# A change to a kernel

A Trainium2 kernel in Tile. Each change is traced through the code before it is run; then its result is given, and at the end why.

## The inputs

From the reference program:

~~~python
D_MODEL = 1024
BATCH = 1
SEQ = 2048
DEPTH = 2
GRID_W = 64
CTX_LEN = 256
D_MIX = D_MODEL
W_F = D_MIX // 4
W_ATT = D_MIX // 4
W_CONV = D_MIX // 4
W_POOL = D_MIX // 4
HEAD_DIM = 64
N_HEADS = W_ATT // HEAD_DIM
N_KV_HEADS = N_HEADS // 2
GQA = N_HEADS // N_KV_HEADS
KV_DIM = N_KV_HEADS * HEAD_DIM
ATT_SCALE = HEAD_DIM ** -0.5
ROPE_FREQS = HEAD_DIM // 4
ROPE_THETA = 10000.0
Q_BLOCK = 128
F_HEADS = 4
F_DIM = W_F // F_HEADS
CONV_W = 3
POOL_WINDOWS = (2, 4, 8, 16)
POOL_DIM = W_POOL // len(POOL_WINDOWS)
EPS = 1e-6
SPLIT_WIDTHS = (W_ATT, KV_DIM, KV_DIM, W_ATT, W_F, W_F, W_CONV, W_CONV, W_CONV, W_CONV, W_POOL, W_POOL)
D_IN = sum(SPLIT_WIDTHS)
kernel_name = "hymba_style_parallel_hybrid_dit"
_drawn_inputs = setup_inputs
def setup_inputs(seed: int = 0) -> dict:
    key = jax.random.key(seed)
    ks = jax.random.split(key, 20)
    f32 = jnp.float32
    nrm = lambda k, shape: jax.random.normal(k, shape, f32)
    return {
        "x": nrm(ks[0], (BATCH, SEQ, D_MODEL)),
        "c": nrm(ks[1], (BATCH, D_MODEL)),
        "ctx": nrm(ks[2], (BATCH, CTX_LEN, D_MODEL)),
        "c_ctx": nrm(ks[3], (D_MODEL,)),
        "w_mod": nrm(ks[4], (DEPTH, D_MODEL, 3 * D_MODEL)) * (0.5 * D_MODEL ** -0.5),
        "b_mod": nrm(ks[5], (DEPTH, 3 * D_MODEL)) * 0.02,
        "norm_g": 1.0 + 0.05 * nrm(ks[6], (DEPTH, D_MODEL)),
        "w_in": nrm(ks[7], (DEPTH, D_MODEL, D_IN)) * D_MODEL ** -0.5,
        "q_gain": 1.0 + 0.05 * nrm(ks[8], (DEPTH, HEAD_DIM)),
        "k_gain": 1.0 + 0.05 * nrm(ks[9], (DEPTH, HEAD_DIM)),
        "w_fourier": nrm(ks[10], (DEPTH, W_F, W_F)) * W_F ** -0.5,
        "conv_w": nrm(ks[11], (DEPTH, CONV_W, W_CONV)) * CONV_W ** -0.5,
        "conv_b": nrm(ks[12], (DEPTH, W_CONV)) * 0.02,
        "pool_w": nrm(ks[13], (DEPTH, len(POOL_WINDOWS), POOL_DIM, POOL_DIM)) * POOL_DIM ** -0.5,
        "pool_scale": 1.0 + 0.1 * nrm(ks[14], (DEPTH, W_POOL)),
        "w_out": nrm(ks[15], (DEPTH, D_MIX, D_MODEL)) * D_MIX ** -0.5,
    }
def setup_inputs(seed=0):
    import zlib
    import numpy as np
    out = dict(_drawn_inputs(seed))
    spreads = {}
    factors = {'ctx': 8.0,
     'c_ctx': 8.0,
     'b_mod': 2.788,
     'q_gain': 8.0,
     'k_gain': 8.0,
     'conv_b': 8.0,
     'pool_scale': 4.677}
    for name, (base, spread) in spreads.items():
        noise = np.random.default_rng([zlib.crc32(name.encode()), seed]).standard_normal(out[name].shape)
        drawn = base * np.exp(spread * noise) if base else spread * noise
        out[name] = __import__('jax').numpy.asarray(drawn.astype(out[name].dtype))
    for name, factor in factors.items():
        out[name] = (out[name] * factor).astype(out[name].dtype)
    return out
~~~

## The kernel

This version passes the check below. Parts that the changes do not touch are left out, as marked.

~~~python
import math
from contextlib import ExitStack
import numpy as np
import concourse.bass as bass
import concourse.tile as tile
from concourse import bass_isa, mybir
from concourse._compat import with_exitstack
F32 = mybir.dt.float32
F32R = mybir.dt.float32r
F16 = mybir.dt.float16
BF16 = mybir.dt.bfloat16
ACTF = mybir.ActivationFunctionType
# ... lines 13 to 16 left out
DEPTH = 2
D = 1024
KC = 8
NCTX = 256
SEQ = 2048
G = NCTX + SEQ
EPS = 1e-6
BLK = [(0, 256)] + [(256 + 512 * i, 512) for i in range(4)]
# ... lines 25 to 28 left out
R_C, R_L, L_ROWS = 0, 16, 42
R_G, R_BM, R_CW, R_CB, R_PS = 0, 8, 32, 38, 40
QW = 194
LOGIT = 4096.0
PSHIFT = 13.0 * math.log(2.0)
MROW = 2.0 ** 15
TINY = 1e-30
@with_exitstack
def hybrid_kernel(ctx: ExitStack, tc: tile.TileContext, T, out):
    nc = tc.nc
    PE, ACT, DVE, POOL, SP = nc.tensor, nc.scalar, nc.vector, nc.gpsimd, nc.sync
    def pool(name, bufs=1, **kw):
        return ctx.enter_context(tc.tile_pool(name=name, bufs=bufs, **kw))
    const = pool("const")
    slot = pool("slot", 26)
# ... lines 44 to 50 stand in the diff
        def bank(dt=F32):
            i[0] += 1
            tag = tags[i[0] % len(tags)]
            return banks[tag].tile([128, 2048 // mybir.dt.size(dt)], dt, tag=tag, name=tag)
        return bank
    st_bank, mx_bank, pv_bank, fl_bank = (ring(t) for t in ("st", "mx", "pv", "fl"))
    tok_bank, aux_bank, gate_bank = ring("st", "pv"), ring("mx", "fl"), ring("st", "fl")
    def big(shape, dt, name):
        return slot.tile(shape, dt, tag="s", name=name)
    def wst(shape, dt, name):
        return wst_p.tile(shape, dt, tag="wst", name=name)
    mixd = tc.dram_tile([8, 128, G], F32, name="mixd")
    zd = tc.dram_tile([8, 128, G], F32, name="zd")
    qd = tc.dram_tile([18, 128, 4, 192], F16, name="qd")
# ... lines 65 to 71 stand in the diff
    vrow = big([nvec, 128], F32, "vrow")
    SP.dma_start(out=vrow, in_=T["vecs"])
    id16 = const.tile([128, 128], F16, name="id16")
    DVE.tensor_copy(out=id16, in_=id32)
    nh = const.tile([128, 8], F32, name="nh")
    POOL.memset(nh, -0.5)
    ones = const.tile([128, 128], F32, name="ones")
    POOL.memset(ones, 1.0)
    vec = const.tile([128, nvec], F32, name="vec")
    pst = st_bank()
    PE.transpose(out=pst[:, 0:nvec], in_=vrow, identity=id32[0:nvec, 0:nvec])
    DVE.tensor_copy(out=vec, in_=pst[:, 0:nvec])
    sc32 = const.tile([128, KC, 2], F32, name="sc32")
    ACT.activation(out=sc32.rearrange("p k s -> p s k"), in_=vec[:, 0:16].rearrange("p (s k) -> p s k", s=2), func=ACTF.Silu)
    sc = const.tile([128, KC, 4], F32R, name="sc")
    ACT.copy(out=sc[:, :, 0:2], in_=sc32)
    DVE.tensor_tensor(out=sc[:, :, 2:4], in0=sc32, in1=sc[:, :, 0:2].bitcast(F32), op=ALU.subtract)
    gain = const.tile([128, DEPTH, 4, 64], F32, name="gain")
# ... lines 90 to 92 left out
    def col(L, r, n=1):
        o = R_L + L * L_ROWS + r
        return vec[:, o:o + n]
    def absmax(src, name="am"):
        mx = sm.tile([128, 1], F32, tag="mx", name="mx")
        DVE.tensor_reduce(out=mx, in_=src, axis=AX.X, op=ALU.max, apply_absolute_value=True)
        am = sm.tile([128, 1], F32, tag="am", name=name)
        POOL.partition_all_reduce(am, mx, 128, RED.absmax)
        return am
    def scales(am, top, tag):
        inv = sm.tile([128, 1], F32, tag=tag + "i", name=tag + "i")
        DVE.tensor_scalar(out=inv, in0=am, scalar1=TINY, scalar2=1.0 / top, op0=ALU.max, op1=ALU.mult)
        s = sm.tile([128, 1], F32, tag=tag + "s", name=tag + "s")
        DVE.reciprocal(s, inv)
        return s, inv
    def split_scaled(src, s, hi, lo):
        ACT.activation(out=hi, in_=src, func=ACTF.Copy, scale=s)
        DVE.scalar_tensor_tensor(out=lo, in0=src, scalar=s, in1=hi, op0=ALU.mult, op1=ALU.subtract)
    modT = {}
    def modulate(L, c, bank, tp, wide=256):
# ... lines 113 to 118 stand in the diff
            for j in range(2):
                k = 2 * i + j
                for f in range(0, 512, wide):
                    a = slice(f, f + wide)
                    hi = tp.tile([128, wide], F32R, tag="hi", name="wmh")
# ... lines 124 to 132 stand in the diff
        for j in range(4):
            PE.transpose(out=pt[:, j, :], in_=row[:, j * 128:(j + 1) * 128], identity=id32[0:4, 0:4])
        m = modT[L][:, 4 * c:4 * c + 4, :]
        DVE.tensor_tensor(out=m, in0=pt[:, :, 0:2], in1=col(L, R_BM + 4 * c, 4).unsqueeze(2).to_broadcast([128, 4, 2]), op=ALU.add)
        DVE.tensor_tensor(out=m, in0=pt[:, :, 2:4], in1=m, op=ALU.add)
    aff = {}
    def affine(L):
        m = modT[L]
        ab = mod_p.tile([128, 2, KC, 2], F32, tag="ab", name="ab")
        t = sm.tile([128, KC, 2], F32, tag="abt", name="abt")
        DVE.scalar_tensor_tensor(out=ab[:, 0], in0=m[:, 8:16, :], scalar=1.0,
                                 in1=col(L, R_G, 8).unsqueeze(2).to_broadcast([128, KC, 2]), op0=ALU.add, op1=ALU.mult)
        u = sm.tile([128, KC, 2], F32, tag="abu", name="abu")
        DVE.scalar_tensor_tensor(out=t, in0=ab[:, 0], scalar=-1.0, in1=ab[:, 0], op0=ALU.mult, op1=ALU.max)
        DVE.scalar_tensor_tensor(out=u, in0=m[:, 0:8, :], scalar=-1.0, in1=m[:, 0:8, :], op0=ALU.mult, op1=ALU.max)
        DVE.scalar_tensor_tensor(out=t, in0=t, scalar=32.0, in1=u, op0=ALU.mult, op1=ALU.add)
        am = absmax(t.rearrange("p k s -> p (k s)"))
        inv = mod_p.tile([128, 1], F32, tag="invh", name="invh")
        DVE.tensor_scalar(out=inv, in0=am, scalar1=TINY, scalar2=2.0 ** -14, op0=ALU.max, op1=ALU.mult)
        s = sm.tile([128, 1], F32, tag="sh", name="sh")
        DVE.reciprocal(s, inv)
        DVE.tensor_scalar(out=ab[:, 0], in0=ab[:, 0], scalar1=s, scalar2=None, op0=ALU.mult)
        DVE.tensor_scalar(out=ab[:, 1], in0=m[:, 0:8, :], scalar1=s, scalar2=None, op0=ALU.mult)
        aff[L] = (ab, inv)
    hT = {}
    def alloc_h(b):
        n = BLK[b][1]
        per = 2048 // n
        hT[b] = [[big([128, per, n], F16, f"h{b}{part}{i}") for i in range(KC // per)] for part in range(2)]
    def h_ap(b, part, k, t0, n, nk=1):
        per = 2048 // BLK[b][1]
        t = hT[b][part][k // per]
        return t[:, k % per, t0:t0 + n] if nk == 1 else t[:, k % per:k % per + nk, t0:t0 + n]
    def rms_scale(ss, n, count, tag):
        ms = sm.tile([128, 8], F32, tag=tag, name=tag)[:, 0:n]
        POOL.tensor_scalar(out=ms, in0=ss, scalar1=1.0 / count, scalar2=EPS, op0=ALU.mult, op1=ALU.add)
        POOL.tensor_tensor(out=ms, in0=ms, in1=nh[:, 0:n], op=ALU.pow)
        return ms
    def prep_tile(L, b, t, xt, tmp, psum):
        ab, _ = aff[L]
        s = 1 if b == 0 else 0
        xn = tmp.tile([128, D], F32, tag="xn", name="xn")
# ... lines 175 to 184 stand in the diff
                k = 4 * half + j
                PE.transpose(out=pt[:, j * 128:(j + 1) * 128], in_=xn[:, k * 128:(k + 1) * 128], identity=id32)
            h32 = tmp.tile([128, 4, 128], F32, tag="h32", name="h32")
            for j in range(4):
                k = 4 * half + j
                DVE.tensor_scalar(out=h32[:, j, :], in0=pt[:, j * 128:(j + 1) * 128], scalar1=ab[:, 0, k, s:s + 1],
                                  scalar2=ab[:, 1, k, s:s + 1], op0=ALU.mult, op1=ALU.add)
            hi = h_ap(b, 0, 4 * half, t * 128, 128, 4)
            ACT.copy(out=hi, in_=h32)
            POOL.tensor_tensor(out=h_ap(b, 1, 4 * half, t * 128, 128, 4), in0=h32, in1=hi, op=ALU.subtract)
    def load_w(L, g):
        st = wst([128, 1024], F32, "wst")
        SP.dma_start(out=st, in_=T["w_in"][L, g])
        am = absmax(st)
        s, m = scales(am, 2.0 ** 14, "w")
        w = wsp_p.tile([128, 2, KC, 128], F16, tag="w", name="w")
        split_scaled(st, s, w[:, 0].rearrange("p k f -> p (k f)"), w[:, 1].rearrange("p k f -> p (k f)"))
        inv = wsp_p.tile([128, 1], F32, tag="winv", name="winv")
        DVE.tensor_tensor(out=inv, in0=m, in1=aff[L][1], op=ALU.mult)
        return w, inv
    PASSES = ((0, 0), (1, 0), (0, 1))
    def feat_major(w, b, bank):
        n = BLK[b][1]
        ps = bank()[:, 0:n]
        for k in range(KC):
            for i, (wp, hp) in enumerate(PASSES):
                PE.matmul(out=ps, lhsT=w[:, wp, k, :], rhs=h_ap(b, hp, k, 0, n),
                          start=(k == 0 and i == 0), stop=(k == KC - 1 and i == 2))
            if k % 2:
                yield n
        return ps
    def tok_major(w, b):
        nt = BLK[b][1] // 128
        ps = tok_bank()[:, 0:nt * 128].rearrange("p (t f) -> p t f", f=128)
        for t in range(nt):
            for k in range(KC):
                for i, (wp, hp) in enumerate(PASSES):
                    PE.matmul(out=ps[:, t, :], lhsT=h_ap(b, hp, k, t * 128, 128), rhs=w[:, wp, k, :],
                              start=(k == 0 and i == 0), stop=(k == KC - 1 and i == 2))
# ... lines 224 to 227 left out
        DVE.tensor_reduce(out=stat[L][0][:, c:c + 1], in_=o, axis=AX.X, op=ALU.max, apply_absolute_value=True)
# ... lines 229 to 231 left out
    def token_groups(L, tp):
        mxs = mod_p.tile([128, 80], F32, tag="mxs", name="mxs")
        POOL.memset(mxs, 0.0)
        zms = mod_p.tile([128, 16], F32, tag="zms", name="zms")
        POOL.memset(zms, 0.0)
        vms = mod_p.tile([128, 8], F32, tag="vms", name="vms")
        POOL.memset(vms, 0.0)
# ... lines 239 to 241 left out
        def fourier_in(j, w, b):
            g0, n = BLK[b]
            ps = tok_major(w[0], b)
            u = buf("u")[:, 0:n].rearrange("p (t f) -> p t f", f=128)
            ACT.activation(out=u, in_=ps, func=ACTF.Copy, scale=w[1])
            SP.dma_start(out=ud[j, g0 // 128:(g0 + n) // 128].rearrange("t p f -> p t f"), in_=u)
        def values(w, b):
            g0, n = BLK[b]
            ps = tok_major(w[0], b)
            v = buf("vr")[:, 0:n]
            ACT.activation(out=v.rearrange("p (t f) -> p t f", f=128), in_=ps, func=ACTF.Copy, scale=w[1])
            DVE.tensor_reduce(out=vms[:, b:b + 1], in_=v, axis=AX.X, op=ALU.max, apply_absolute_value=True)
            SP.dma_start(out=vd[g0 // 128:(g0 + n) // 128].rearrange("t p f -> p t f"), in_=v.rearrange("p (t f) -> p t f", f=128))
        gm = sm.tile([128, 1], F32, tag="gm", name="gm")
        DVE.tensor_reduce(out=gm, in_=gain[:, L, 0, :], axis=AX.X, op=ALU.max, apply_absolute_value=True)
        gi = sm.tile([128, 1], F32, tag="gi", name="gi")
        DVE.tensor_scalar(out=gi, in0=gm, scalar1=TINY, scalar2=8.0 / 2.0 ** 14, op0=ALU.max, op1=ALU.mult)
        gs = sm.tile([128, 1], F32, tag="gs", name="gs")
        DVE.reciprocal(gs, gi)
        gk = sm.tile([128, 1], F32, tag="gk", name="gk")
        DVE.tensor_scalar(out=gk, in0=gm, scalar1=TINY, scalar2=LOGIT / 2.0 ** 14, op0=ALU.max, op1=ALU.mult)
        gq = tp.tile([128, 4, 64], F32, tag="gq", name="gq")
        DVE.tensor_scalar(out=gq[:, 0:2], in0=gain[:, L, 0:2], scalar1=gs, scalar2=None, op0=ALU.mult)
        DVE.tensor_scalar(out=gq[:, 2:4], in0=gain[:, L, 2:4], scalar1=gk, scalar2=None, op0=ALU.mult)
        def rope_table(b, key):
            i = 2 if key else 0
            if b == 0:
                return gq[:, i].unsqueeze(1).to_broadcast([128, 2, 64]), None
            tb = tp.tile([128, 2, 4, 64], F32, tag="rope", name="rope")
            t0 = (BLK[b][0] - NCTX) // 128
            SP.dma_start(out=tb, in_=T["k_rope"][:, :, t0:t0 + 4, :])
            for a in range(2):
                POOL.tensor_tensor(out=tb[:, a], in0=tb[:, a], in1=gq[:, i + a].unsqueeze(1).to_broadcast([128, 4, 64]), op=ALU.mult)
            return tb[:, 0], tb[:, 1]
        def heads(g, w, b, table):
            g0, n = BLK[b]
# ... lines 278 to 281 left out
            ACT.activation(out=sq.rearrange("p (t f) -> p t f", f=128), in_=ps, func=ACTF.Square, scale=w[1])
            ss = sm.tile([128, 8], F32, tag="ssq", name="ssq")[:, 0:2 * nt]
# ... lines 284 to 318 left out
        def block(b):
            on = b in layer_blocks(L)
            if on:
                for j in range(2):
                    fourier_in(j, wu[j], b)
            heads(K0, wk, b, rope_table(b, True))
            values(wv, b)
            if on:
                table = rope_table(b, False)
                for j in range(2):
                    heads(Q0 + j, wq[j], b, table)
        return block
    def gate_groups(L, tp):
        for row, g in enumerate((ZF, ZF + 1, ZA, ZA + 1, ZC, ZC + 1, ZP, ZP + 1)):
            wz, iz = load_w(L, g)
            for b in layer_blocks(L):
                g0, n = BLK[b]
                ps = yield from feat_major(wz, b, gate_bank)
                z = tp.tile([128, 512], F32, tag="z", name="z")[:, 0:n]
                ACT.activation(out=z, in_=ps, func=ACTF.Silu, scale=iz)
                if row in (Z_A, Z_A + 1):
                    c = stat[L][3]
                    DVE.tensor_reduce(out=stat[L][2][:, c:c + 1], in_=z, axis=AX.X, op=ALU.max, apply_absolute_value=True)
                    stat[L][3] += 1
                SP.dma_start(out=zd[row, :, g0:g0 + n], in_=z)
    def local_groups(L, tp):
        blocks = layer_blocks(L)
# ... lines 346 to 349 left out
        def halo(t, prev, b, w):
# ... lines 351 to 357 left out
            if last and w == 16:
                POOL.memset(t[:, 16 + n:24 + n], 0.0)
        for j in range(2):
# ... lines 361 to 364 left out
            for b in blocks:
                g0, n = BLK[b]
                first, last = ends(b)
                pt, pb = tb, bb
                lo = 0 if first else -8
                hi = n if last else n - 8
                w = hi - lo
                z = ebuf("zc")[:, 0:w]
                SP.dma_start(out=z, in_=zd[Z_C + j, :, g0 + lo:g0 + hi])
                ps = yield from feat_major(wc, b, fl_bank)
                c_sb = ebuf("c_sb")
                ACT.activation(out=c_sb[:, 0:n], in_=ps, func=ACTF.Copy, scale=ic)
                ps = yield from feat_major(wh, b, fl_bank)
# ... lines 378 to 380 left out
                ps = yield from feat_major(wb, b, fl_bank)
                bb = ebuf("bb")
                ACT.activation(out=bb[:, 8:8 + n], in_=ps, func=ACTF.Copy, scale=ib)
                halo(bb, pb, b, 8)
                y = ebuf("y")[:, 0:w]
                c0 = 16 + lo
                POOL.tensor_scalar(out=y, in0=tb[:, c0:c0 + w], scalar1=col(L, R_CW + 2 + j), scalar2=col(L, R_CB + j),
                                   op0=ALU.mult, op1=ALU.add)
                DVE.scalar_tensor_tensor(out=y, in0=tb[:, c0 - 1:c0 - 1 + w], scalar=col(L, R_CW + j), in1=y, op0=ALU.mult, op1=ALU.add)
                DVE.scalar_tensor_tensor(out=y, in0=tb[:, c0 + 1:c0 + 1 + w], scalar=col(L, R_CW + 4 + j), in1=y, op0=ALU.mult, op1=ALU.add)
                POOL.tensor_tensor(out=y, in0=y, in1=bb[:, 8 + lo:8 + hi], op=ALU.mult)
                POOL.tensor_tensor(out=y, in0=y, in1=z, op=ALU.mult)
                track(L, y)
                SP.dma_start(out=mixd[MO_C + j, :, g0 + lo:g0 + hi], in_=y)
        for j in range(2):
            wu, iu = load_w(L, UP + j)
            pw32 = tp.tile([128, 128], F32, tag="pw32", name="pw32")
            POOL.memset(pw32, 0.0)
            for i in range(2):
                SP.dma_start(out=pw32[64 * i:64 * i + 64, 64 * i:64 * i + 64], in_=T["pool_w"][L, 2 * j + i])
            pw = tp.tile([128, 2, 128], F32R, tag="pw", name="pw")
            ACT.copy(out=pw[:, 0], in_=pw32)
            DVE.tensor_tensor(out=pw[:, 1], in0=pw32, in1=pw[:, 0].bitcast(F32), op=ALU.subtract)
            ub = None
            for b in blocks:
                g0, n = BLK[b]
                first, last = ends(b)
                pu = ub
                lo = 0 if first else -8
                hi = n if last else n - 8
                w = hi - lo
                z = ebuf("zp")[:, 0:w]
                SP.dma_start(out=z, in_=zd[Z_P + j, :, g0 + lo:g0 + hi])
                ps = yield from feat_major(wu, b, fl_bank)
                ub = ebuf("ub")
                ACT.activation(out=ub[:, 16:16 + n], in_=ps, func=ACTF.Copy, scale=iu)
                halo(ub, pu, b, 16)
                c0, c1 = 16 + lo, 16 + hi
                W = ebuf("W")
                def add(o, src, d, a, e, p0=0, p1=128):
                    POOL.tensor_tensor(out=o[p0:p1, a:e], in0=src[p0:p1, a - d[0]:e - d[0]], in1=src[p0:p1, a + d[1]:e + d[1]], op=ALU.add)
                A = ebuf("A")
                if j == 0:
                    add(W, ub, (1, 0), c0, c1, 0, 64)
                    add(A, ub, (1, 0), c0 - 1, c1 + 1, 64, 128)
                    add(W, A, (1, 1), c0, c1, 64, 128)
                else:
                    add(A, ub, (1, 0), c0 - 7, c1 + 7)
                    B = ebuf("B")
                    add(B, A, (1, 1), c0 - 6, c1 + 6)
                    add(W, B, (2, 2), c0, c1, 0, 64)
                    add(A, B, (2, 2), c0 - 4, c1 + 4, 64, 128)
                    add(W, A, (4, 4), c0, c1, 64, 128)
                if first:
                    POOL.tensor_tensor(out=W[:, c0:c0 + 8], in0=W[:, c0:c0 + 8], in1=edge[:, j, 0:8], op=ALU.mult)
                if last:
                    POOL.tensor_tensor(out=W[:, c1 - 8:c1], in0=W[:, c1 - 8:c1], in1=edge[:, j, 8:16], op=ALU.mult)
                DVE.scalar_tensor_tensor(out=W[:, c0:c1], in0=W[:, c0:c1], scalar=invw[:, j:j + 1], in1=ub[:, c0:c1], op0=ALU.mult, op1=ALU.subtract)
                dh = tp.tile([128, 520], F32R, tag="dh", name="dh")
                dl = tp.tile([128, 520], F32R, tag="dl", name="dl")
                ACT.copy(out=dh[:, 0:w], in_=W[:, c0:c1])
                DVE.tensor_tensor(out=dl[:, 0:w], in0=W[:, c0:c1], in1=dh[:, 0:w].bitcast(F32), op=ALU.subtract)
                o = ebuf("o")[:, 0:w]
                for a, e in ((0, min(w, 512)), (512, w)):
                    if e <= a:
                        continue
                    ps = fl_bank()[:, 0:e - a]
                    PE.matmul(out=ps, lhsT=pw[:, 0], rhs=dh[:, a:e], start=True, stop=False)
                    PE.matmul(out=ps, lhsT=pw[:, 1], rhs=dh[:, a:e], start=False, stop=False)
                    PE.matmul(out=ps, lhsT=pw[:, 0], rhs=dl[:, a:e], start=False, stop=True)
                    DVE.scalar_tensor_tensor(out=o[:, a:e], in0=ps, scalar=col(L, R_PS + j), in1=z[:, a:e], op0=ALU.mult, op1=ALU.mult)
                track(L, o)
                SP.dma_start(out=mixd[MO_P + j, :, g0 + lo:g0 + hi], in_=o)
    def split_r(dst, src, act_in=None):
        ACT.copy(out=dst[0], in_=src)
        DVE.tensor_tensor(out=dst[1], in0=src, in1=dst[0].bitcast(F32), op=ALU.subtract)
# ... lines 457 to 463 stand in the diff
        for cs in range(2):
            for j in range(2):
                ps = mx_bank()[:, 0:256]
                PE.matmul(out=ps, lhsT=cd[:, cs, :], rhs=wf[:, j, :], start=True, stop=True)
                split_r((wms[0][:, cs, j, :], wms[1][:, cs, j, :]), ps)
        def dft(dst, terms, n):
            ps = mx_bank()[:, 0:256]
            k = 0
            for data, table in terms:
                for dp, tp_ in ((0, 0), (0, 1), (1, 0)):
                    PE.matmul(out=ps, lhsT=data[:, dp, :], rhs=table[:, tp_, :], start=(k == 0), stop=(k == 3 * len(terms) - 1))
                    k += 1
            split_r(dst, ps)
        c = math.cos(math.pi / 4)
        c1, c3 = math.cos(math.pi / 8), math.cos(3 * math.pi / 8)
        pq = {}
        for j in range(2):
            us = [ub([128, 8, 128], F32, f"u{j}{i}") for i in range(2)]
            for i in range(2):
                SP.dma_start(out=us[i], in_=ud[j, 2 + 8 * i:10 + 8 * i].rearrange("t p f -> p t f"))
            oo = ub([128, 8, 128], F32, "oo")
            cd_ = ub([128, 8, 128], F32, "cd_")
            tmp = ub([128, 8, 128], F32, "ftmp")
# ... lines 487 to 491 left out
            AD, SU = ALU.add, ALU.subtract
            tt(oo[:, 1:8], us[0][:, 1:8], us[1][:, 7:0:-1], SU)
            tt(ee[:, 1:8], us[0][:, 1:8], us[1][:, 7:0:-1], AD, POOL)
            tt(oo[:, 0], us[0][:, 0], us[1][:, 0], SU)
            tt(ee[:, 0], us[0][:, 0], us[1][:, 0], AD, POOL)
            tt(ab_[:, 1:4], ee[:, 1:4], ee[:, 7:4:-1], AD, POOL)
            tt(ab_[:, 4:7], ee[:, 1:4], ee[:, 7:4:-1], SU)
            tt(cd_[:, 1:4], oo[:, 1:4], oo[:, 7:4:-1], SU, POOL)
# ... lines 500 to 507 left out
            def piece(name):
                return tp.tile([128, 128], F32, tag="t32", name=name)
            def emit(k):
                dtab = tp.tile([128, 384], F32, tag="dtab", name="dtab")
                SP.dma_start(out=dtab, in_=T["k_dft"][k])
                tab = tp.tile([128, 2, 384], F32R, tag="tab", name="tab")
                split_r((tab[:, 0], tab[:, 1]), dtab)
                trd = tp.tile([128, 2, 128], F32R, tag="td", name="trd")
                split_r((trd[:, 0], trd[:, 1]), tr[k])
                terms = [(trd, tab[:, :, 128:384])]
                if k in ti:
                    tid = tp.tile([128, 2, 128], F32R, tag="td", name="tid")
                    split_r((tid[:, 0], tid[:, 1]), ti[k])
                    terms.append((tid, tab[:, :, 0:256]))
# ... lines 522 to 530 left out
            yield
# ... lines 532 to 546 left out
            yield
# ... lines 548 to 554 left out
            yield
# ... lines 556 to 558 left out
            yield
# ... lines 560 to 578 left out
        if L == 0:
# ... lines 580 to 584 left out
            tab = ub([128, 2, 2, 256], F32R, "tabc")
            split_r((tab[:, 0], tab[:, 1]), tab32)
            pqs = [ub([128, 2, 2, 256], F32R, f"pqc{i}") for i in range(2)]
            for j in range(2):
                for k in range(2):
                    t32 = tp.tile([128, 128], F32, tag="t32", name="t32")
                    DVE.tensor_tensor(out=t32, in0=uc[:, j, 0, :], in1=uc[:, j, 1, :], op=ALU.subtract if k else ALU.add)
                    td = tp.tile([128, 2, 128], F32R, tag="td", name="td")
                    split_r((td[:, 0], td[:, 1]), t32)
                    dft((pqs[0][:, j, k, :], pqs[1][:, j, k, :]), [(td, tab[:, :, k, :])], 256)
            for f in range(2):
                e, osb = mix_channels(wm, f, lambda hl, j, s: pqs[hl][:, j, :, 128 * s:128 * s + 128], 2, tp)
# ... lines 597 to 603 left out
        for f in range(2):
            ys = [ub([128, 1024], F32, f"y{i}") for i in range(2)]
            yv = [y.rearrange("p (a k) -> p k a", k=16) for y in ys]
            for grp, nk in ((0, 4), (1, 4), (2, 1)):
                e, osb = mix_channels(wm, f, lambda hl, j, s: pq[j, grp, hl][:, 0:nk, 128 * s:128 * s + 128], nk, tp)
# ... lines 609 to 625 left out
    def mix_channels(wm, f, src, nk, tp):
# ... lines 627 to 634 left out
        osb = tp.tile([128, 4, 128], F32, tag="osb", name="osb")[:, 0:nk]
        ACT.copy(out=osb, in_=part(1))
        return part(0), osb
    def keys_values(L, tp):
# ... lines 639 to 642 left out
        DVE.tensor_copy(out=vinv, in_=vi)
        vmk = mod_p.tile([128, 1], F32, tag="vmk", name="vmk")
        DVE.tensor_copy(out=vmk, in_=vm)
# ... lines 646 to 655 left out
        for b in range(5):
            g0, n = BLK[b]
            nt = n // 128
            t0 = g0 // 128
            kr = tp.tile([128, 4, 256], F16, tag="zt", name="kr")[:, 0:nt]
# ... lines 661 to 672 left out
            vr = tp.tile([128, 3, 2, 64], F32, tag="zt", name="vr")
# ... lines 674 to 678 left out
    class Head:
        def __init__(self, L, kvs, b, h, tp):
            self.L, self.kvs, self.b, self.h, self.tp = L, kvs, b, h, tp
        def front(self):
            b, h, tp, kvs = self.b, self.h, self.tp, self.kvs
            g0, n = BLK[b]
            nt = n // 128
            kv = h // 2
            qb = tp.tile([128, 4, QW], F16, tag="qb", name="qb")[:, 0:nt]
# ... lines 688 to 691 left out
            qhh = tp.tile([128, 512], F16, tag="qhh", name="qhh")[:, 0:n]
# ... lines 693 to 695 left out
            mp = sm.tile([128, 4, 5], F32, tag="mp", name="mp")
# ... lines 697 to 708 left out
            qlm = tp.tile([128, 512], F16, tag="qlm", name="qlm")[:, 0:n]
# ... lines 710 to 716 left out
        def main(self):
# ... lines 718 to 721 left out
            qhh, qlm = self.q
# ... lines 723 to 725 left out
            def values(kt, lo):
                v = V[kt // 6][:, kt % 6, kv, :]
                for t in range(nt):
                    p = parts[kt][lo][:, t * 128:(t + 1) * 128]
                    if lo:
                        PE.matmul(out=pv[t // 2][:, t % 2, 0:66], lhsT=p, rhs=v[:, 0:66], start=False, stop=(kt == nk - 1), skip_group_check=True)
                    else:
                        PE.matmul(out=pv[t // 2][:, t % 2, :], lhsT=p, rhs=v, start=(kt == 0 and t % 2 == 0), stop=False, skip_group_check=True)
            for kt in range(nk + 2):
                if kt < nk:
                    ps = st_bank()[:, 0:n]
                    PE.matmul(out=ps, lhsT=self.k_tile(0, kt), rhs=qhh, start=True, stop=False)
                    PE.matmul(out=ps, lhsT=self.k_tile(1, kt)[0:65, :], rhs=qlm[0:65, :], start=False, stop=True)
                    p32 = tp.tile([128, 512], F32, tag="p32", name="p32")[:, 0:n]
                    ph = tp.tile([128, 512], F16, tag="ph", name="ph")[:, 0:n]
                    pl = tp.tile([128, 512], F16, tag="pl", name="pl")[:, 0:n]
                    ACT.activation(out=ph, in_=ps, func=ACTF.Exp, scale=1.0 / LOGIT)
                    ACT.activation(out=p32, in_=ps, func=ACTF.Exp, scale=1.0 / LOGIT)
                    DVE.tensor_tensor(out=pl, in0=p32, in1=ph, op=ALU.subtract)
                    parts[kt] = ph, pl
# ... lines 746 to 749 left out
                if kt < nk:
                    yield
            self.acc = acc = tp.tile([128, 4, 130], F32, tag="acc", name="acc")[:, 0:nt]
            for i in range(len(pv)):
                ACT.copy(out=acc[:, 2 * i:2 * i + 2, :], in_=pv[i])
        def back(self, o32):
            L, b, h, tp, acc = self.L, self.b, self.h, self.tp, self.acc
            g0, n = BLK[b]
            nt = n // 128
            if h % 2 == 0:
                o32[0] = tp.tile([128, 4, 128], F32, tag="o32", name="o32")[:, 0:nt]
            o = o32[0]
            rc = sm.tile([128, 4], F32, tag="rc", name="rc")[:, 0:nt]
            DVE.reciprocal(rc, acc[:, :, 64])
            DVE.tensor_scalar(out=rc, in0=rc, scalar1=self.kvs["vinv"], scalar2=None, op0=ALU.mult)
            POOL.tensor_tensor(out=acc[:, :, 0:64], in0=acc[:, :, 0:64], in1=acc[:, :, 66:130], op=ALU.add)
            DVE.tensor_tensor(out=o[:, :, h % 2 * 64:h % 2 * 64 + 64], in0=acc[:, :, 0:64], in1=rc.unsqueeze(2).to_broadcast([128, nt, 64]), op=ALU.mult)
            if h % 2:
                j = h // 2
                zt = tp.tile([128, 512], F32, tag="zt", name="zt")[:, 0:n]
                SP.dma_start(out=zt, in_=zd[Z_A + j, :, g0:g0 + n])
                pt = mx_bank()
                for t in range(nt):
                    PE.transpose(out=pt[:, t * 128:(t + 1) * 128], in_=o[:, t, :], identity=id32)
                DVE.tensor_tensor(out=zt, in0=pt[:, 0:n], in1=zt, op=ALU.mult)
                SP.dma_start(out=mixd[MO_A + j, :, g0:g0 + n], in_=zt)
    def attention(heads):
        o32 = [None]
        for _ in heads[0].front():
            pass
        for i, hd in enumerate(heads):
            ahead = heads[i + 1].front() if i + 1 < len(heads) else iter(())
            for j, _ in enumerate(hd.main()):
                if j == 1 and i:
                    heads[i - 1].back(o32)
                if j % 3 == 0:
                    next(ahead, 0)
                yield
            for _ in ahead:
                pass
        heads[-1].back(o32)
    wo, gate, fm = [], {}, {}
    def project_setup(L, kvs):
        mxs, _, zms, _, _ = stat[L]
        zm = absmax(zms)
        mm = absmax(mxs)
        m = sm.tile([128, 1], F32, tag="mm", name="mm")
        DVE.tensor_tensor(out=m, in0=zm, in1=kvs["vm"], op=ALU.mult)
        DVE.tensor_tensor(out=m, in0=m, in1=mm, op=ALU.max)
        fs, fi = scales(m, 2.0 ** 14, "f")
        f = mod_p.tile([128, 1], F32, tag="f", name="f")
        DVE.tensor_copy(out=f, in_=fs)
        fm["f"] = f
        s, wi = fm["wo"]
        for k in MIX_ROWS:
            st = wst([128, 1024], F32, "wst")
            SP.dma_start(out=st, in_=T["w_out"][L, k])
            w = big([128, 2, 1024], F16, f"wo{k}")
            split_scaled(st, s, w[:, 0], w[:, 1])
            wo.append(w)
        fm["inv"] = mod_p.tile([128, 1], F32, tag="oinvk", name="oinvk")
        DVE.tensor_tensor(out=fm["inv"], in0=fi, in1=wi, op=ALU.mult)
    def out_scale(L):
        del wo[:]
        wmx = sm.tile([128, 8], F32, tag="wmx", name="wmx")
        for k in range(KC):
            st = wst([128, 1024], F32, "wst")
            SP.dma_start(out=st, in_=T["w_out"][L, k])
            DVE.tensor_reduce(out=wmx[:, k:k + 1], in_=st, axis=AX.X, op=ALU.max, apply_absolute_value=True)
        m = absmax(wmx)
        wi = mod_p.tile([128, 1], F32, tag="woi", name="woi")
        DVE.tensor_scalar(out=wi, in0=m, scalar1=TINY, scalar2=2.0 ** -14, op0=ALU.max, op1=ALU.mult)
        s = mod_p.tile([128, 1], F32, tag="wos", name="wos")
# ... lines 823 to 871 stand in the diff
                return
    def chain(*gens):
        for g in gens:
            yield from g
    SP.dma_start(out=gain, in_=T["gains"].partition_broadcast(128))
    SP.dma_start(out=edge, in_=T["k_edge"])
# ... lines 878 to 901 stand in the diff
        for i in range(total):
            steps(gen, 1)
            for j, (g, n) in enumerate(others):
# ... lines 905 to 955 stand in the diff
    f8 = np.float64
    f4 = np.float32
    c = {"k_id": np.eye(128, dtype=f4)}
    inv = (f4(10000.0) ** (-np.arange(16, dtype=f4) / f4(16))).astype(f4)
    pos = np.arange(SEQ)
    row = ((pos // 64).astype(f4)[:, None] * inv).astype(f8)
    cl = ((pos % 64).astype(f4)[:, None] * inv).astype(f8)
    cos = np.concatenate([np.cos(row), np.cos(cl)] * 2, 1)
    sin = np.concatenate([np.sin(row), np.sin(cl)], 1)
    sin = np.concatenate([-sin, sin], 1)
    rope = np.stack([cos, sin]).reshape(2, 16, 128, 64).transpose(2, 0, 1, 3)
    c["k_rope"] = np.ascontiguousarray(rope).astype(f4)
    n1 = np.arange(128)[:, None]
    k1 = np.arange(128)[None]
    dft = []
    for k in range(9):
        a = 2 * np.pi * ((n1 * (k + 16 * k1)) % 2048) / 2048.0
        dft.append(np.concatenate([-np.sin(a), np.cos(a), np.sin(a)], 1) / math.sqrt(2048.0))
    c["k_dft"] = np.stack(dft).astype(f4)
    dft = []
    for k in range(2):
        a = 2 * np.pi * ((n1 * (k + 2 * k1)) % 256) / 256.0
        dft.append(np.concatenate([np.cos(a), np.sin(a)], 1) / 16.0)
# ... lines 979 to 986 left out
    edge = np.ones((128, 2, 16))
    invw = np.zeros((128, 2))
    for i, w in enumerate((2, 4, 8, 16)):
        j, r = i // 2, slice(64 * (i % 2), 64 * (i % 2) + 64)
        left, right = w // 2, w - 1 - w // 2
        invw[r, j] = 1.0 / w
        for p in range(8):
            edge[r, j, p] = w / (min(p, left) + right + 1.0)
            edge[r, j, 8 + p] = w / (left + 1.0 + min(7 - p, right))
# ... lines 996 to 998 left out
def kernel(**inputs):
    import concourse.bacc as _bacc
    from concourse.bass_utils import run_bass_kernel_spmd as _run
    a = {k: np.asarray(v) for k, v in inputs.items()}
# ... lines 1003 to 1007 left out
    w_in = a["w_in"][:, :, cols].reshape(DEPTH, KC, 128, -1, 128).transpose(0, 3, 2, 1, 4)
    w_mod = a["w_mod"].reshape(DEPTH, KC // 2, 2, 128, 6, 512).transpose(0, 4, 1, 3, 2, 5)
    rows = [a["c"].reshape(8, 128), a["c_ctx"].reshape(8, 128)]
    for L in range(DEPTH):
        rows += [a["norm_g"][L].reshape(8, 128), a["b_mod"][L].reshape(24, 128), a["conv_w"][L].reshape(6, 128),
                 a["conv_b"][L].reshape(2, 128), a["pool_scale"][L].reshape(2, 128)]
    ins = {
        "x": a["x"].reshape(SEQ, D),
        "ctx": a["ctx"].reshape(NCTX, D),
        "vecs": np.concatenate(rows, 0),
        "gains": np.stack([a["q_gain"][:, perm], a["q_gain"][:, swap], a["k_gain"][:, perm], a["k_gain"][:, swap]], 1),
        "w_in": w_in.reshape(DEPTH, -1, 128, 1024),
        "w_mod": w_mod.reshape(DEPTH, 6, KC // 2, 128, 1024),
        "w_out": a["w_out"].reshape(DEPTH, KC, 128, D),
# ... lines 1022 to 1024 left out
    ins.update(_constants())
    nc = _bacc.Bacc("TRN2", target_bir_lowering=False, num_devices=1)
    arrays, T = {}, {}
    for name, v in ins.items():
        v = np.ascontiguousarray(v)
        arrays[f"in_{name}_dram"] = v
        T[name] = nc.dram_tensor(f"in_{name}_dram", v.shape, mybir.dt.from_np(v.dtype), kind="ExternalInput").ap()
    out = nc.dram_tensor("out_0_dram", (SEQ, D), F32, kind="ExternalOutput").ap()
    with tile.TileContext(nc) as tc:
        hybrid_kernel(tc, T, out)
    r = _run(nc, [arrays], core_ids=[0])
    return r.results[0]["out_0_dram"].reshape(1, SEQ, D)
~~~

## The check

Each version is built for the chip and then run in the instruction-level simulator with its race detector on. The run must end, and the outputs must be finite and agree with the reference within bounds. A version can fail by a data race, a semaphore race, a deadlock, NaN or inf, wrong values, a read of memory that it has not written, or a refusal by the build. The simulator fills memory that was never written with NaN and refuses most reads of bytes that still belong to an earlier tile. Tile gives a tile its slot at its first write; tiles of one tag take their slots in the order in which the code first writes them, while other ready work may be reordered; a deadlock over slots is found when the kernel is built.

## Change 1, to the kernel above

~~~diff
--- before.py
+++ after.py
@@ -44,7 +44,7 @@
     wst_p = pool("wst", 4)
     wsp_p = pool("wsp", 6)
     mod_p = pool("mod", 2)
-    sm = pool("sm", 4)
+    sm = pool("sm", 3)
     banks = {tag: pool("ps_" + tag, 2, space=PSUM) for tag in ("st", "mx", "pv", "fl")}
     def ring(*tags):
         i = [0]
@@ -65,7 +65,7 @@
     kd = tc.dram_tile([18, 128, 256], F16, name="kd")
     vd = tc.dram_tile([18, 128, 128], F32, name="vd")
     ud = tc.dram_tile([2, 18, 128, 128], F32, name="ud")
-    xd = tc.dram_tile([SEQ, D], F32, name="xd")
+    xd = tc.dram_tile([G, D], F32, name="xd")
     id32 = const.tile([128, 128], F32, name="id32")
     SP.dma_start(out=id32, in_=T["k_id"])
     nvec = R_L + DEPTH * L_ROWS
@@ -113,6 +113,11 @@
         if L not in modT:
             modT[L] = mod_p.tile([128, 24, 2], F32, tag="modT", name="modT")
         o = bank()
+        late = []
+        def product(k, f, hi, lo):
+            a = slice(f, f + wide)
+            PE.matmul(out=o[0:4, a], lhsT=sc[:, k, :], rhs=hi, start=(k == 0 and f == 0), stop=False, skip_group_check=True)
+            PE.matmul(out=o[0:2, a], lhsT=sc[:, k, 0:2], rhs=lo, start=False, stop=(k == KC - 1), skip_group_check=True)
         for i in range(KC // 2):
             w = (big if wide == 512 else wst)([128, 2, 512], F32, "wm")
             SP.dma_start(out=w, in_=T["w_mod"][L, c, i].rearrange("p (k f) -> p k f", k=2))
@@ -124,9 +129,11 @@
                     ACT.copy(out=hi, in_=w[:, j, a])
                     lo = tp.tile([128, wide], F32R, tag="lo", name="wml")
                     DVE.tensor_tensor(out=lo, in0=w[:, j, a], in1=hi.bitcast(F32), op=ALU.subtract)
-                    PE.matmul(out=o[0:4, a], lhsT=sc[:, k, :], rhs=hi, start=(k == 0 and f == 0), stop=False, skip_group_check=True)
-                    PE.matmul(out=o[0:2, a], lhsT=sc[:, k, 0:2], rhs=lo, start=False, stop=(k == KC - 1), skip_group_check=True)
+                    if late:
+                        product(*late.pop())
+                    late.append((k, f, hi, lo))
             yield
+        product(*late.pop())
         row = big([4, 512], F32, "row") if wide == 512 else tp.tile([4, 512], F32, tag="row", name="row")
         DVE.tensor_copy(out=row, in_=o[0:4])
         pt = bank()[:, 0:16].rearrange("p (g r) -> p g r", r=4)
@@ -175,10 +182,7 @@
         ss = sm.tile([128, 1], F32, tag="ss", name="ss")
         ACT.activation(out=xn, in_=xt, func=ACTF.Square, accum_out=ss)
         rstd = rms_scale(ss, 1, D, "rx")
-        if L == 0:
-            ACT.activation(out=xn, in_=xt, func=ACTF.Copy, scale=rstd)
-        else:
-            POOL.tensor_scalar(out=xn, in0=xt, scalar1=rstd, scalar2=1.0, op0=ALU.mult, op1=ALU.mult)
+        ACT.activation(out=xn, in_=xt, func=ACTF.Copy, scale=rstd)
         for half in range(2):
             pt = psum()
             for j in range(4):
@@ -457,7 +461,7 @@
     def fourier(L, tp):
         def ub(shape, dt, name):
             return tp.tile(shape, dt, tag="u", name=name)
-        wf = tp.tile([128, 2, 256], F32, tag="wf", name="wf")
+        wf = ub([128, 2, 256], F32, "wf")
         SP.dma_start(out=wf, in_=T["w_fourier"][L].rearrange("(j p) f -> p j f", p=128))
         wms = [tp.tile([128, 2, 2, 256], F32R, tag="wm", name=f"wm{i}") for i in range(2)]
         wm = lambda hl, cs, j, f: wms[hl][:, cs, j, 128 * f:128 * f + 128]
@@ -823,49 +827,53 @@
         DVE.reciprocal(s, wi)
         fm["wo"] = s, wi
     def set_gate(L, s_, tp):
+        dg = tp.tile([128, 8, 128], F32, tag="mix", name="dg")
+        DVE.tensor_tensor(out=dg, in0=id32.unsqueeze(1).to_broadcast([128, 8, 128]),
+                          in1=modT[L][:, 16:24, s_].unsqueeze(2).to_broadcast([128, 8, 128]), op=ALU.mult)
         g = tp.tile([128, 1024], F32, tag="gate", name="gate")
         for half in range(2):
             pg = fl_bank()
-            for j in range(4):
-                k = 4 * half + j
-                dg = tp.tile([128, 128], F32, tag="dg", name="dg")
-                DVE.tensor_scalar(out=dg, in0=id32, scalar1=modT[L][:, 16 + k, s_:s_ + 1], scalar2=None, op0=ALU.mult)
-                PE.matmul(out=pg[:, j * 128:(j + 1) * 128], lhsT=ones, rhs=dg, start=True, stop=True)
+            PE.matmul(out=pg, lhsT=ones, rhs=dg[:, 4 * half:4 * half + 4, :].rearrange("p j f -> p (j f)"), start=True, stop=True)
             ACT.activation(out=g[:, half * 512:(half + 1) * 512], in_=pg, func=ACTF.Copy, scale=fm["inv"])
         gate[0] = g
-    def project(L, b, tp):
-        g0, n = BLK[b]
+    def source(L, tok):
+        if L > 0:
+            return xd[tok:tok + 128]
+        return T["ctx"][tok:tok + 128] if tok < NCTX else T["x"][tok - NCTX:tok - NCTX + 128]
+    def project(L, blocks, tp):
         f = fm["f"]
-        if b < 2:
-            set_gate(L, 1 if b == 0 else 0, tp)
-        for t in range(n // 128):
-            tok = g0 + t * 128
+        toks = [BLK[b][0] + t * 128 for b in blocks for t in range(BLK[b][1] // 128)]
+        def load(tok):
             mx = tp.tile([128, 8, 128], F32, tag="mix", name="mix")
             SP.dma_start(out=mx, in_=mixd[:, :, tok:tok + 128].rearrange("c p t -> p c t"))
             xt = tp.tile([128, D], F32, tag="x", name="xt")
-            if L == 0:
-                SP.dma_start(out=xt, in_=T["ctx"][tok:tok + 128] if b == 0 else T["x"][tok - NCTX:tok - NCTX + 128])
-            else:
-                SP.dma_start(out=xt, in_=xd[tok - NCTX:tok - NCTX + 128])
+            SP.dma_start(out=xt, in_=source(L, tok))
             ml = tp.tile([128, 2, 8, 128], F16, tag="ml", name="ml")
             split_scaled(mx, f, ml[:, 0], ml[:, 1])
+            return xt, ml
+        for i, tok in enumerate(toks):
+            s_ = 1 if tok < NCTX else 0
+            if gate.get("s") != (L, s_):
+                set_gate(L, s_, tp)
+                gate["s"] = (L, s_)
+            if i == 0:
+                ahead = load(tok)
+            xt, ml = ahead
+            if i + 1 < len(toks):
+                ahead = load(toks[i + 1])
             for half in range(2):
                 ps = fl_bank()
                 for k in range(KC):
-                    for i, (wp, mp) in enumerate(PASSES):
+                    for j, (wp, mp) in enumerate(PASSES):
                         PE.matmul(out=ps, lhsT=ml[:, mp, k, :], rhs=wo[k][:, wp, half * 512:(half + 1) * 512],
-                                  start=(k == 0 and i == 0), stop=(k == KC - 1 and i == 2))
+                                  start=(k == 0 and j == 0), stop=(k == KC - 1 and j == 2))
+                    if k % 2:
+                        yield
+                h = slice(half * 512, (half + 1) * 512)
                 ot = tp.tile([128, 512], F32, tag="ot", name="ot")
-                DVE.tensor_tensor(out=ot, in0=ps, in1=gate[0][:, half * 512:(half + 1) * 512], op=ALU.mult)
-                POOL.tensor_tensor(out=xt[:, half * 512:(half + 1) * 512], in0=xt[:, half * 512:(half + 1) * 512], in1=ot, op=ALU.add)
-            if L == DEPTH - 1:
-                SP.dma_start(out=out[tok - NCTX:tok - NCTX + 128], in_=xt)
-            else:
-                if b > 0:
-                    SP.dma_start(out=xd[tok - NCTX:tok - NCTX + 128], in_=xt)
-                if t == 0:
-                    alloc_h(b)
-                prep_tile(L + 1, b, t, xt, tp, mx_bank)
+                DVE.tensor_tensor(out=ot, in0=ps, in1=gate[0][:, h], op=ALU.mult)
+                DVE.tensor_tensor(out=xt[:, h], in0=xt[:, h], in1=ot, op=ALU.add)
+            SP.dma_start(out=out[tok - NCTX:tok - NCTX + 128] if L == DEPTH - 1 else xd[tok:tok + 128], in_=xt)
     def steps(gen, n):
         for _ in range(n):
             if next(gen, 0) == 0:
@@ -878,24 +886,23 @@
     SP.dma_start(out=invw, in_=T["k_invw"])
     SP.dma_start(out=cd, in_=T["k_cd"])
     TOKEN = {"s": 4, "ko": 1, "qo": 1, "rope": 1, "gq": 1}
+    def prep(L, b, tp, psum):
+        alloc_h(b)
+        g0, n = BLK[b]
+        for t in range(n // 128):
+            xt = tp.tile([128, D], F32, tag="x", name="xt")
+            SP.dma_start(out=xt, in_=source(L, g0 + t * 128))
+            prep_tile(L, b, t, xt, tp, psum)
     with ExitStack() as st:
-        tp = TagPool(st, tc, "s0", {**TOKEN, "s": 4, "rope": 1, "x": 4, "xn": 2, "h32": 2, "hi": 2, "lo": 2})
+        tp = TagPool(st, tc, "s0", {**TOKEN, "x": 4, "xn": 2, "h32": 2, "hi": 2, "lo": 2})
         for _ in chain(*(modulate(0, c, aux_bank, tp, 512) for c in range(4))):
             pass
         affine(0)
-        def prep(b):
-            alloc_h(b)
-            g0, n = BLK[b]
-            for t in range(n // 128):
-                tok = g0 + t * 128
-                xt = tp.tile([128, D], F32, tag="x", name="xt")
-                SP.dma_start(out=xt, in_=T["ctx"][tok:tok + 128] if b == 0 else T["x"][tok - NCTX:tok - NCTX + 128])
-                prep_tile(0, b, t, xt, tp, aux_bank)
-        prep(0)
+        prep(0, 0, tp, aux_bank)
         block = token_groups(0, tp)
         for b in range(5):
             if b + 1 < 5:
-                prep(b + 1)
+                prep(0, b + 1, tp, aux_bank)
             block(b)
     def spread(gen, others, total):
         done = [0] * len(others)
@@ -905,51 +912,53 @@
                 k = n * (i + 1) // total
                 steps(g, k - done[j])
                 done[j] = k
-        for g in [gen] + [g for g, _ in others]:
+        for g, _ in others:
             steps(g, 1 << 30)
     for L in range(DEPTH):
         blocks = layer_blocks(L)
         nb = len(blocks)
         with ExitStack() as st:
-            fp = TagPool(st, tc, f"f{L}", {"u": 5, "wm": 2, "wf": 1, "t32": 3, "td": 3, "osb": 1, "dtab": 1, "tab": 1,
-                                           "pq800": 1, "pq801": 1, "pq810": 1, "pq811": 1, "z": 2, "row": 1, "hi": 1, "lo": 1})
+            fp = TagPool(st, tc, f"f{L}", {"u": 5, "wm": 2, "t32": 3, "td": 3, "osb": 1, "dtab": 1, "tab": 1,
+                                           "pq800": 1, "pq801": 1, "pq810": 1, "pq811": 1, "z": 2, "row": 1, "hi": 2, "lo": 2})
             mods = chain(*(modulate(i, c, pv_bank, fp) for i, c in ([(0, 4), (0, 5)] + [(1, c) for c in range(6)] if L == 0 else [])))
-            spread(gate_groups(L, fp), [(fourier(L, fp), 30), (mods, 40)], 8 * 4 * nb)
+            spread(gate_groups(L, fp), [(fourier(L, fp), 30), (mods, 40)], 8 * 4 * nb + 1)
             if L == 0:
                 affine(1)
+        right = ExitStack()
+        ap = TagPool(right, tc, f"a{L}", {"qb": 2, "o32": 1, "qhh": 2, "qlm": 2, "p32": 2, "ph": 3, "pl": 3, "acc": 1, "zt": 2}, "right")
         with ExitStack() as st:
-            ap = TagPool(st, tc, f"a{L}", {"qb": 3, "o32": 1, "qhh": 2, "qlm": 2, "p32": 2, "ph": 3, "pl": 3, "acc": 1, "zt": 2,
-                                           "e": 9, "pw32": 1, "pw": 1, "dh": 1, "dl": 1})
-            fill = local_groups(L, ap)
+            lp = TagPool(st, tc, f"l{L}", {"e": 9, "pw32": 1, "pw": 1, "dh": 1, "dl": 1})
+            fill = local_groups(L, lp)
             steps(fill, 2 * 4)
             kvs = keys_values(L, ap)
             out_scale(L)
             att = attention([Head(L, kvs, b, h, ap) for b in blocks for h in range(4)])
-            n = 16 * 18 + (8 if L == 0 else 0)
-            total = 8 * 4 * nb - 8
-            end = n * 7 // 8
-            for i in range(n):
-                steps(att, 1)
-                if i < end:
-                    steps(fill, total * (i + 1) // end - total * i // end)
-                if i == end:
-                    steps(fill, 1 << 30)
-                    project_setup(L, kvs)
-            steps(att, 1)
+            early = blocks[:-2]
+            n = sum(4 * (2 if b == 0 else 18) for b in early)
+            spread(att, [(fill, 8 * 4 * nb - 8)], n)
         with ExitStack() as st:
-            tags = {"mix": 1, "ml": 2, "ot": 1, "gate": 1, "dg": 1, "x": 3}
+            tp = TagPool(st, tc, f"p{L}", {"mix": 1, "ml": 2, "ot": 1, "gate": 1, "x": 2})
+            project_setup(L, kvs)
+            steps(att, 12)
+            spread(att, [(project(L, early, tp), sum(BLK[b][1] // 16 for b in early))], 2 * 72 - 12)
+            right.close()
+            late = project(L, blocks[-2:], tp)
             if L + 1 < DEPTH:
-                tags.update({"xn": 1, "h32": 1, **TOKEN})
-            tp = TagPool(st, tc, f"p{L}", tags)
-            if L + 1 < DEPTH:
-                block = token_groups(L + 1, tp)
-            for b in blocks:
-                project(L, b, tp)
-                if L + 1 < DEPTH:
-                    block(b)
+                with ExitStack() as st2:
+                    sp = TagPool(st2, tc, f"s{L + 1}", {**TOKEN, "s": 3, "x": 2, "xn": 1, "h32": 1}, "right")
+                    block = token_groups(L + 1, sp)
+                    for b in range(5):
+                        prep(L + 1, b, sp, mx_bank)
+                        if b == 2:
+                            steps(late, 1 << 30)
+                        steps(late, 16)
+                        if b:
+                            block(b - 1)
+                    block(4)
+            steps(late, 1 << 30)
 class TagPool:
-    def __init__(self, st, tc, name, bufs):
-        self.p = {k: st.enter_context(tc.tile_pool(name=f"{name}_{k}", bufs=n, reuse_waits="tile")) for k, n in bufs.items()}
+    def __init__(self, st, tc, name, bufs, side=None):
+        self.p = {k: st.enter_context(tc.tile_pool(name=f"{name}_{k}", bufs=n, side=side, reuse_waits="tile")) for k, n in bufs.items()}
     def tile(self, shape, dt, tag, name):
         return self.p[tag].tile(shape, dt, tag=tag, name=name)
 def _constants():
~~~

### Trace

1. Hunks in diff order.
- `sm` goes from 4 to 3 bufs per tag.
- `xd` grows from SEQ to G rows.
- `modulate` defers each pair of matmuls by one chunk through `late` (tags hi, lo; bank `o`).
- `prep_tile` normalises on ACT in both layers.
- `wf` moves from its own tag to tag "u".
- `set_gate` builds one [128,8,128] `dg` in tag "mix" and does one matmul per half.
- `project` becomes a generator over blocks, with `source` and a load-ahead.
- `prep` is generalised and takes L.
- `spread` no longer drains `gen`; only `others` are drained.
- The attention phase is split: pools `a{L}` on the right side, `l{L}` and `p{L}` on the left. The closing `steps(att, 1)` is gone, and `steps(att, 12)` and `spread(att, ..., 2 * 72 - 12)` stand in its place.
- `TagPool` gains `side`.

2. `sm` at 3. Which tags have several live tiles? `project_setup` holds two "am" tiles (`zm`, `mm`) until the product and the maximum that read them. `vm` reaches it through `vmk`, which lives in `mod_p`. `load_w` consumes "wi" at `DVE.tensor_tensor(out=inv, in0=m, ...)`. Printed lifetimes need at most two, so three slots suffice.

3. `modulate`. With wide=512: k=0 writes hi0/lo0 and appends; k=1 writes hi1/lo1, then `product(0,0,...)` runs with start=True; k=2 needs a third hi, which reuses hi0 after its product, issued earlier. Two slots suffice, and both pools give 2. The last product, (7, 0), is issued by `product(*late.pop())` before `row` reads `o[0:4]`. With wide=256 the order is (0,0), (0,256), (1,0) and so on to (7,256). Only the first has start=True, so the bank's bits are cleared once and the columns at f=256 overwrite on their first write, as the Trainium skill's PSUM page states for clear bits. The values are the same as before.

4. `wf` in "u": 2 KiB in a pool whose largest tiles are 4 KiB. The printed reader is the `wms` loop, which precedes `us`, `oo`, `cd_` and `ftmp`. Those are five tiles, and the fifth takes the slot that `wf` leaves, after matmuls already issued. Lines 487 to 491 are left out; nothing printed blocks it.

5. `set_gate`. `dg` is DVE-written in SBUF from two broadcasts, which is legal. The matmul has 512 fp32 columns, exactly one bank. Tag "mix" has one slot: at i=2 of L=0 (tok 256) the mx for tok 256 was loaded and split already, so `dg` follows it, and the next `load` follows `dg`'s matmuls. No cycle. The old gate's readers are all issued before the new gate is written.

6. `project` slots. At trip i, xt(i) and xt(i+1) are live: x has 2. ml(i) and ml(i+1): ml has 2. For i=0, `load(toks[0])` then `load(toks[1])`; for i=2, xt(3) waits for the store of xt(1), issued before. It closes at the last trip too, where nothing is loaded ahead. Is the row of `xd` written before `prep(1, b, ...)` reads it? Blocks 0 to 2 come from the early project, which `spread` drains as an `other`. Blocks 3 and 4 come from `late`, drained at b == 2, before `prep` at b = 3. Those reads are covered.

7. Slots of tag "s" in that phase: `wo` takes 8; hT takes 2 for block 0 and 4 for each of the others, 18 in all. The sum is 26, which equals `slot = pool("slot", 26)`. It fits, if K and V are released by then; their allocation is left out.

8. Gate count. `gate_groups` yields 8 groups times nb blocks times 4, i.e. 32·nb times. The new total is `8 * 4 * nb + 1`, so the final next() executes the code after the last yield, including the last `zd` store. The +1 replaces the removed drain here.

9. Attention count. Does the same replacement exist for `att`? `main` yields for each kt < nk: 2 times for b = 0, 18 otherwise. After its last yield, the loop still has kt = nk and nk+1, then `self.acc`, the ACT copies; then `attention` runs `heads[-1].back(o32)`. For L=0 the total yields are 4·2 + 16·18 = 296. The old loop called steps(att, 1) 296 times and then once more, `steps(att, 1)`, which ran that tail.

10. The new calls for L=0: early = blocks 0, 1, 2, so n = 4·(2+18+18) = 152. Then `steps(att, 12)`, then `spread(att, ..., 2 * 72 - 12)` = 132. Sum 152 + 12 + 132 = 296. The 296th next() returns at yield 296, the one for kt = 17 of head (b=4, h=3). Does anything resume it? `spread` ends with `for g, _ in others`, and `att` is `gen`, not in `others`. After it comes `right.close()`, then only `late` is stepped. The generator is abandoned at its last yield.

11. Is the boundary at 152 harmless? There `att` waits at the last yield of (b=2, h=3). The 12 further steps run its tail, and at j == 1 of (b=3, h=0) call `heads[i - 1].back(o32)`. So the early blocks' mixd rows are stored before `project(L, early, tp)` starts. That boundary is sound; only the end lacks a step.

12. What is lost: `back` of (b=4, h=3). With h odd it holds `SP.dma_start(out=mixd[MO_A + j, :, g0:g0 + n], in_=zt)` with j=1, g0=1792, n=512. The h=2 `back`, called at j == 1 of the last head, fills only half of `o32` and stores nothing, since the store is under `if h % 2`. So mixd[MO_A+1, :, 1792:2304] has no writer in layer 0. The other mixd stores go to MO_C and MO_P rows printed, and the Fourier rows lie in left-out lines under their own index.

13. Who reads it? `late` over blocks 3 and 4 loads `mixd[:, :, tok:tok + 128]` for tok = 1792, 1920, 2048, 2176, all eight rows. Row MO_A+1 there is DRAM that was never written, filled with NaN by the simulator. Through `split_scaled` and the matmuls that row feeds every column of those tokens, then `xd`, then layer 1. Layer 1 repeats the omission: n = 2·72 = 144, then 12 + 132, total 288 = 16·18.

14. Remaining places. The unfinished `pv` group and the last ph/pl tiles are written and have no later reader; nothing waits for them for ever. `sp` on the right opens after `right.close()`. The ACT normalise with a [128,1] scale is a legal ACTIVATE.

15. Weighing. One certain fault was found: the attention generator is one next() short, so the last head pair's store never exists and the late projection reads unwritten DRAM in layer 0. It holds on every schedule. The read precedes the NaN it yields, so the forecast is a read of never-written memory, with NaN (E) as the other face of the same fault.

Verdict before the run: it reads memory that it has not written, or goes out of bounds (chance of passing: 4 in 100).

### Result

The version produced NaN or inf.

~~~text
NonfiniteError: mixd_87 has 16384 nan elements, 12.5%
~~~

## Trying a fix

Steps 10, 12 and 13 found it. A `mixd` load holds 128 x 8 x 128 elements, and the row `MO_A + 1` is 128 x 128 = 16384 of them, 12.5%: the `nan` count of `mixd_87`. One more step of `att` before `right.close()` supplies the store.

~~~diff
--- before.py
+++ after.py
@@ -942,4 +942,5 @@
             steps(att, 12)
             spread(att, [(project(L, early, tp), sum(BLK[b][1] // 16 for b in early))], 2 * 72 - 12)
+            steps(att, 1)
             right.close()
             late = project(L, blocks[-2:], tp)
~~~

The 297th step in layer 0 and the 289th in layer 1 run the last `values`, the copies into `acc` and `back`, so the row is stored before `late` is stepped. The tail writes one more `acc`, whose earlier user was read at j == 1, and its pools are still open. The gate count already has its +1. The build and layer 0 up to this read passed; layer 1 under the new pools is untested, a modest risk. Chance of passing: 88 in 100.

The patched version passed the check.

The run confirms that the missing step was the whole fault for this check; the patched version was not run on a chip. The patch cures it by emitting the last tail and its store, and gives up no part of the change. Raising the total `2 * 72 - 12` by one would be another place. That this step runs the last `values` rests on left-out lines 746 to 749, a likely reading.

## Why change 1 failed

The deciding rule comes from the code: a generator's code after its n-th yield needs an n+1-th `next`. Before the change the closing `steps(att, 1)` gave it. Tile orders a load behind a store that the code issues before it, but cannot supply one that was never emitted. A chip would be harmed too: its program lacks the same store and would use whatever the DRAM held (not run).

The trace in hindsight. Steps 9, 10 and 12 decided it, and step 13 named the reader.

Step 15 is false in "The read precedes the NaN it yields, so the forecast is a read of never-written memory": the run reported `NonfiniteError` on `mixd` data, not a refused read. The step had named NaN only as the other face of the fault.

The patched version settles the doubts of steps 4 and 7 for this check, and step 14's remarks on `sp` and on the ACT normalise. Step 14's unfinished `pv` group stands only in the failing version, which was built and ran as far as the NaN report. Step 4 rested on left-out lines for the other "u" tiles, and step 7 on the unseen allocation of K and V. Step 13's consequences for `xd` and layer 1 were not seen in a run. No second fault showed.

To carry over. When a change stops draining a generator and replaces the drain by counted steps, count its yields and check that one further `next` runs the code after the last yield, above all a store that a later load needs.
